# A change to a kernel

A Trainium2 kernel in raw Bass. Each change is traced through the code before it is run; then its result is given, and at the end why.

## The inputs

From the reference program:

~~~python
D_MODEL = 1024
BATCH = 1
SEQ = 512
DEPTH = 1
DEC_BATCH = 8
DEC_SEQ = 4
PAST_LEN = 2048
PAGE_SIZE = 128
N_HEADS = 8
HEAD_DIM = 64
D_ATTN = N_HEADS * HEAD_DIM
MOBA_BLOCK = 256
MOBA_TOPK = 3
Q_BLOCK = 128
N_GROUPS = 8
D_SGU = 512
GROUP_DIM = D_SGU // N_GROUPS
CHUNK = 128
N_BUCKETS = 32
MAX_DISTANCE = 128
EPS = 1e-6
LN_EPS = 1e-5
SPLIT_POINTS = (D_ATTN, 2 * D_ATTN, 3 * D_ATTN, 4 * D_ATTN, 4 * D_ATTN + D_SGU, 4 * D_ATTN + 2 * D_SGU, 4 * D_ATTN + 3 * D_SGU, 4 * D_ATTN + 3 * D_SGU + D_MODEL)
D_IN_PROJ = 4 * D_ATTN + 3 * D_SGU + 2 * D_MODEL
kernel_name = 'hybrid_moba_gmlp_decode_step'
_drawn_inputs = setup_inputs
def setup_inputs(seed: int = 0) -> dict:
    key = jax.random.key(seed)
    ks = jax.random.split(key, 18)
    n_pages = PAST_LEN // PAGE_SIZE
    n_used = DEC_BATCH * n_pages
    n_phys = (5 * n_used) // 4
    nrm = jax.random.normal
    f32 = jnp.float32
    x_prompt = nrm(ks[0], (BATCH, SEQ, D_MODEL), f32)
    x_sample = nrm(ks[1], (DEC_BATCH, DEC_SEQ, D_MODEL), f32)
    cache_k = nrm(ks[2], (DEPTH, n_phys, PAGE_SIZE, N_HEADS, HEAD_DIM), f32)
    cache_v = nrm(ks[3], (DEPTH, n_phys, PAGE_SIZE, N_HEADS, HEAD_DIM), f32)
    page_table = jax.random.permutation(ks[4], n_phys)[:n_used].reshape(DEC_BATCH, n_pages).astype(jnp.int32)
    rel_bias = 0.5 * nrm(ks[5], (N_BUCKETS, N_HEADS), f32)
    norm_g = 1.0 + 0.1 * nrm(ks[6], (DEPTH, D_MODEL), f32)
    w_in = nrm(ks[7], (DEPTH, D_MODEL, D_IN_PROJ), f32) * D_MODEL ** -0.5
    sgu_ln_g = 1.0 + 0.1 * nrm(ks[8], (DEPTH, D_SGU), f32)
    sgu_ln_b = 0.02 * nrm(ks[9], (DEPTH, D_SGU), f32)
    w_s = nrm(ks[10], (DEPTH, N_GROUPS, CHUNK, CHUNK), f32) * CHUNK ** -0.5
    b_s = 1.0 + 0.1 * nrm(ks[11], (DEPTH, N_GROUPS, CHUNK), f32)
    w_pa = nrm(ks[12], (DEPTH, D_ATTN, D_MODEL), f32) * D_ATTN ** -0.5
    w_pb = nrm(ks[13], (DEPTH, D_SGU, D_MODEL), f32) * D_SGU ** -0.5
    w_o = nrm(ks[14], (DEPTH, D_MODEL, D_MODEL), f32) * D_MODEL ** -0.5
    final_norm_g = 1.0 + 0.1 * nrm(ks[15], (D_MODEL,), f32)
    return {'x_prompt': x_prompt, 'x_sample': x_sample, 'cache_k': cache_k, 'cache_v': cache_v,
            'page_table': page_table, 'rel_bias': rel_bias, 'norm_g': norm_g, 'w_in': w_in,
            'sgu_ln_g': sgu_ln_g, 'sgu_ln_b': sgu_ln_b, 'w_s': w_s, 'b_s': b_s,
            'w_pa': w_pa, 'w_pb': w_pb, 'w_o': w_o, 'final_norm_g': final_norm_g}
def setup_inputs(seed=0):
    import zlib
    import numpy as np
    out = dict(_drawn_inputs(seed))
    spreads = {}
    factors = {'cache_k': 3.185, 'cache_v': 2.94, 'sgu_ln_b': 2.893, 'b_s': 2.74}
    for name, (base, spread) in spreads.items():
        noise = np.random.default_rng([zlib.crc32(name.encode()), seed]).standard_normal(out[name].shape)
        drawn = base * np.exp(spread * noise) if base else spread * noise
        out[name] = jnp.asarray(drawn.astype(out[name].dtype))
    for name, factor in factors.items():
        out[name] = (out[name] * factor).astype(out[name].dtype)
    return out
~~~

## The kernel

This version passes the check below. Parts that the changes do not touch are left out, as marked.

~~~python
import math
from contextlib import ExitStack
import numpy as np
import concourse.bass as bass
from concourse import mybir
F32 = mybir.dt.float32
F32R = mybir.dt.float32r
I32 = mybir.dt.int32
ALU = mybir.AluOpType
ACT = mybir.ActivationFunctionType
AX = mybir.AxisListType
P = 128
DM = 1024
SEQ = 512
NB = 8
TD = 4
NSR = NB * TD
ROWS = SEQ + NSR
HALF = ROWS // 2
KC = DM // P
NH = 8
HD = 64
DA = NH * HD
PAIRS = DA // P
PAST = 2048
PG = 128
NPG = PAST // PG
# ... lines 28 to 32 left out
LN_EPS = 1e-5
UNIT = 8.0
NEG = -1e30
N_IN = 44
N_QKV = 12
PER = 4
N_MIX = 8
N_OUT = 8
N_TILES = N_IN + N_MIX + N_OUT
GA, GU, GV, GB, GMA, GMB = 0, 4, 8, 12, 16, 24
# ... lines 43 to 56 left out
C_ID, C_OSEL, C_TRI = 0, 128, 160
# ... lines 58 to 60 left out
T_TRIL, T_REP, T_DIAG = 0, 128, 160
T_COLS = 192
GATE_STEPS = ([(kind, g0 + x) for g0 in (GV, GU) for kind in ("square", "gelu") for x in (0, 2)]
# ... lines 64 to 90 left out
def build(nc, x_p, x_s, cache_k, cache_v, page_table, rel_bias, norm_g, w_in, ln_g, ln_b, w_s, b_s, w_pa, w_pb,
          w_o, fin_g, cst, ini, sgc, y_p, y_s, k_p, v_p, k_s, v_s, sgu_s):
    with ExitStack() as ctx:
        base = (nc.sbuf_base + 31) // 32 * 32
        top = [base]
        def at(name, shape, dt, offset):
            t = nc.alloc_sbuf_tensor_at(name, shape, dt, offset=offset)
            return t
# ... lines 99 to 105 left out
        def sem(name):
            return ctx.enter_context(nc.semaphore(name))
        x_at = mark()
        XH = sb("XH", [P, KC, ROWS], F32R)
        XL = sb("XL", [P, KC, ROWS], F32R)
        WRAW = sb("WRAW", [P, 2, KC, 2 * P])
        WH = sb("WH", [P, 2, KC, P], F32R)
        WL = sb("WL", [P, 2, KC, P], F32R)
        kv_at = mark()
        KRAW = sb("KRAW", [P, 2, 4, DA])
        VRAW = sb("VRAW", [P, 2, 2, DA])
        KTH = sb("KTH", [P, 2, DA], F32R)
        KTL = sb("KTL", [P, 2, DA], F32R)
        VH = sb("VH", [P, 2, DA], F32R)
        VL = sb("VL", [P, 2, DA], F32R)
        g_at = mark()
        G = sb("G", [P, 32, ROWS])
        CST = sb("CST", [P, C_COLS])
# ... lines 124 to 133 left out
        AO = at("AO", [P, SEQ], F32, top[0] - 4 * DA)[64:128, :]
# ... lines 135 to 151 left out
        GATE = sb("GATE", [32, 8])
# ... lines 153 to 164 left out
        MS = sb("MS", [P, 8])
        RSTD = sb("RSTD", [P, 8])
        NHALF = sb("NHALF", [P, 1])
# ... lines 168 to 171 left out
        XR = at("XR", [P, 5, DM], F32, o); o += 5 * DM * 4
        GBC = at("GBC", [P, DM], F32, o); o += DM * 4
        JUNK = at("JUNK", [P, DM], F32, o); o += DM * 4
        TS = at("TS", [P, 4, ROWS], F32, o); o += 4 * ROWS * 4
        RS = at("RS", [P, 4, 4, P], F32, o); o += 4 * 4 * P * 4
        RSS = at("RSS", [NSR, 4, P], F32, o); o += 4 * P * 4
        INI = at("INI", [NBUCK, I_COLS], F32, o); o += I_COLS * 4
        TAB = at("TAB", [NBUCK, NH], F32, o); o += NH * 4
        TB = at("TB", [NBUCK, TD, 32], F32, o); o += TD * 32 * 4
        VEC = at("VEC", [NH, VLEN], F32, o); o += VLEN * 4
        assert o <= g_at + 32 * ROWS * 4
# ... lines 183 to 201 stand in the diff
        o = g_at + 8 * ROWS * 4
        FX = at("FX", [P, 5, DM], F32, o); o += 5 * DM * 4
        FG = at("FG", [P, DM], F32, o); o += DM * 4
        FJ = at("FJ", [P, DM], F32, o); o += DM * 4
        assert o <= g_at + 32 * ROWS * 4
        BK = [ctx.enter_context(nc.psum_tensor(f"BK{i}", [P, 512], F32)) for i in range(8)]
        KTP = [BK[2], BK[3]]
        SCB = [BK[4], BK[5]]
        PTP = BK[6][:].rearrange("p (g x) -> p g x", g=NPG)
        OUT = BK[7][0:64, :]
        OTP = BK[7][:, 0:32].rearrange("p (c x) -> p c x", c=PAIRS)
        LOC = BK[7][0:32, 64:96]
        PTLP = BK[7][0:32, 96:128]
        IDN = CST[:, C_ID:C_ID + P]
# ... lines 216 to 219 left out
        attn_d = nc.dram_tensor("attn_scratch", [NH, HD, SEQ], F32, kind="Internal").ap()
        skew_d = nc.dram_tensor("skew_scratch", [P, NH, P + VLEN], F32, kind="Internal").ap()
        x_ld = [sem(f"x_ld{r}") for r in range(5)]
        cst_ld, ini_ld, pt_ld, gbc_ld = sem("cst_ld"), sem("ini_ld"), sem("pt_ld"), sem("gbc_ld")
        w_ld = [sem("w_ld0"), sem("w_ld1")]
        k_ld = [sem("k_ld0"), sem("k_ld1")]
        v_ld = [sem("v_ld0"), sem("v_ld1")]
        ss_ok, ms_ok, rstd_ok, xn_ok = sem("ss_ok"), sem("ms_ok"), sem("rstd_ok"), sem("xn_ok")
        xt_pe, xt_hi, xt_lo = sem("xt_pe"), sem("xt_hi"), sem("xt_lo")
        tb_ok, tab_pe, tab_ok, vec_st = sem("tb_ok"), sem("tab_pe"), sem("tab_ok"), sem("vec_st")
        w_hi, w_lo, pj, pj_ev = sem("w_hi"), sem("w_lo"), sem("pj"), sem("pj_ev")
        rows_pe, rs_ev, smp_ok = sem("rows_pe"), sem("rs_ev"), sem("smp_ok")
        ts_st = [sem(f"ts_st{i}") for i in range(4)]
        rs_st = [sem(f"rs_st{i}") for i in range(4)]
        kt_pe, kth, ktl, qk_pe = sem("kt_pe"), sem("kth"), sem("ktl"), sem("qk_pe")
        vh, vl, pv_pe = sem("vh"), sem("vl"), sem("pv_pe")
        qc_ok, loc_pe, sc_ok, eb_ok, ex_ok = sem("qc_ok"), sem("loc_pe"), sem("sc_ok"), sem("eb_ok"), sem("ex_ok")
        ptt_pe, pth_ok, ptl_ok = sem("ptt_pe"), sem("pth_ok"), sem("ptl_ok")
        ots_ok, ot_ev = sem("ots_ok"), sem("ot_ev")
        dchain, pchain, zero_ok = sem("dchain"), sem("pchain"), sem("zero_ok")
        at_ld, qk_ld, av_ld, tp_ld, sgw_ld, ln_ld, bs_ld = (sem(n) for n in ("at_ld", "qk_ld", "av_ld", "tp_ld", "sgw_ld", "ln_ld", "bs_ld"))
        stg_hi, stg_lo = sem("stg_hi"), sem("stg_lo")
        aq_pe, am_ok, ae_ok, ap_ok, at_pe, ath_ok, atl_ok, av_pe, ao_ok = (sem(n) for n in (
            "aq_pe", "am_ok", "ae_ok", "ap_ok", "at_pe", "ath_ok", "atl_ok", "av_pe", "ao_ok"))
        ao_st = sem("ao_st")
        el_act, el_dve, m_ok, y_ok = sem("el_act"), sem("el_dve"), sem("m_ok"), sem("y_ok")
# ... lines 246 to 252 stand in the diff
            if not isinstance(v, int) or v > 0:
                eng.wait_ge(s, v)
        def w_need(m):
# ... lines 256 to 269 stand in the diff
                    sp.dma_start(WRAW[:, slot], w_o[0, :, c:c + 2 * P].rearrange("(k p) n -> p k n", p=P)).then_inc(w_ld[slot], 16)
            else:
                sp.dma_start(WRAW[:, slot], w_in[0, :, bass.ds(m * 2 * P, 2 * P)].rearrange("(k p) n -> p k n", p=P)).then_inc(w_ld[slot], 16)
        @block.sync
        def _(sp):
            for r in range(5):
                if r < 4:
                    sp.dma_start(XR[:, r, :], x_p[0, r * P:(r + 1) * P, :]).then_inc(x_ld[r], 16)
                else:
                    sp.dma_start(XR[0:NSR, r, :], x_s.rearrange("b t d -> (b t) d")).then_inc(x_ld[r], 16)
                if r == 0:
                    sp.dma_start(GBC[:], bass.AP(norm_g.tensor, norm_g.offset, [[0, P], [1, DM]])).then_inc(gbc_ld, 16)
# ... lines 282 to 293 left out
            def load_k(b, q):
                wait(sp, kt_pe, 16 * b + 4 * (q - 1))
                sp.load(k_regs, PTB[0:1, bass.ds(NPG * b + 4 * q, 4)])
                for j in range(4):
                    page = sp.snap(k_regs[j], min_val=0, max_val=cache_k.shape[1] - 1)
                    sp.dma_start(KRAW[:, q % 2, j, :], cache_k[0, bass.ds(page, 1)].rearrange("a p h d -> (a p) (h d)")).then_inc(k_ld[q % 2], 16)
            def load_v(b, q):
                sp.load(v_regs, PTB[0:1, bass.ds(NPG * b + 4 * q, 4)])
                for j in range(4):
                    if j % 2 == 0:
                        wait(sp, vl, 16 * b + 2 * (2 * q + j // 2 - 1))
                    page = sp.snap(v_regs[j], min_val=0, max_val=cache_v.shape[1] - 1)
                    sp.dma_start(VRAW[:, j // 2, j % 2, :], cache_v[0, bass.ds(page, 1)].rearrange("a p h d -> (a p) (h d)")).then_inc(v_ld[j // 2], 16)
            def store_head(a):
                sp.wait_ge(ao_ok, 4 * a + 4)
                sp.dma_start(attn_d[bass.ds(a, 1)].rearrange("a p n -> (a p) n"), AO).then_inc(ao_st, 16)
            def load_head(a):
                wait(sp, aq_pe, 4 * a)
                for x, src in enumerate((q_d, k_d)):
                    sp.dma_start(QKR[:, x, :], src[bass.ds(a, 1)].rearrange("a p n -> (a p) n")).then_inc(qk_ld, 16)
                wait(sp, am_ok, 4 * a)
                sp.dma_start(TPH[:], skew_d[:, bass.ds(a, 1), P - 1:P - 1 + 2 * P].rearrange("p a n -> p (a n)")).then_inc(tp_ld, 16)
                wait(sp, av_pe, 4 * a)
                sp.dma_start(AVR[:], v_p[0, 0].rearrange("(r p) h d -> p r h d", p=P)[:, :, bass.ds(a, 1), :].rearrange("p r a d -> p r (a d)")).then_inc(av_ld, 16)
            def sample(b, pv):
# ... lines 319 to 329 left out
                load_v(b, 0)
                if pv:
                    store_head(b - 1)
# ... lines 333 to 335 left out
                        sp.wait_ge(rs_st[i], 32 * 2)
                    sp.wait_ge(vec_st, 16)
                load_head(b)
            load_k(0, 0)
            sample(0, False)
            sample(1, True)
# ... lines 342 to 361 stand in the diff
                sp.dma_start(FX[:, r, :], x_p[0, r * P:(r + 1) * P, :]).then_inc(fx_ld, 16)
            sp.dma_start(FX[0:NSR, 4, :], x_s.rearrange("b t d -> (b t) d")).then_inc(fx_ld, 16)
            sp.dma_start(FG[:], bass.AP(fin_g.tensor, fin_g.offset, [[0, P], [1, DM]])).then_inc(fg_ld, 16)
            for r in range(5):
                sp.wait_ge(fy_ok, r + 1)
                if r < 4:
                    sp.dma_start(y_p[0, r * P:(r + 1) * P, :], FX[:, r, :]).then_inc(y_st, 16)
                else:
                    sp.dma_start(y_s.rearrange("b t d -> (b t) d"), FX[0:NSR, 4, :]).then_inc(y_st, 16)
# ... lines 371 to 373 left out
        def _(pe):
            mm = pe.matmul
            def half(n, par, h, XA=XH, XB=XL, read=None):
                if h == 0:
                    pe.wait_ge(w_lo, n + 1)
                wait(pe, pj_ev, 2 * n + h - 1 if read is None else read)
                cols = slice(h * HALF, (h + 1) * HALF)
                for k in range(KC):
# ... lines 382 to 384 left out
                    if k == KC - 1:
                        last.then_inc(pj, 1)
# ... lines 387 to 500 left out
            def sample(b, pv):
# ... lines 502 to 524 left out
                scores(LOC, [KSH[:, c, :] for c in range(PAIRS)], [KSL[:, c, :] for c in range(PAIRS)]).then_inc(loc_pe, 1)
                fill(REST - 16)
                pe.wait_ge(ex_ok, 2 * b + 1)
                if pv:
                    pe.wait_ge(ao_ok, 4 * b)
# ... lines 530 to 535 left out
                for p in range(8, NPG):
                    pe.transpose(PTP[:, p, :], SC[:, p * P:(p + 1) * P], IDN[0:32, 0:32])
                pe.transpose(PTLP, SC[:, NPG * P:NPG * P + 32], IDN[0:32, 0:32]).then_inc(ptt_pe, 1)
                fill(64)
            sample(0, False)
            with pe.Fori(1, NB) as b:
                sample(b, True)
            for p in range(NPG):
                a_turn(NH - 1, p)
# ... lines 545 to 594 stand in the diff
                wait(pe, h_ok, u - 3)
                for j in range(4):
                    last = pe.transpose(BK[4 + u % 4][0:n, j * P:(j + 1) * P], G[:, 4 * kk + j, r * P:r * P + n], IDN)
                last.then_inc(fr_pe, 1)
            pe.wait_ge(mx_lo, 2 * N_MIX)
            for j in range(N_OUT):
                n = N_IN + N_MIX + j
                run(half(n, n % 2, 0, MH, ML, 2 * (N_IN + j) - 1))
                if j == 4:
                    pe.wait_ge(pj_ev, 2 * (N_IN + j))
                    for u in range(5):
                        out_rows(u)
                run(half(n, n % 2, 1, MH, ML, 2 * (N_IN + j)))
            pe.wait_ge(pj_ev, 2 * (N_IN + N_OUT))
            for u in range(5, 10):
                out_rows(u)
        @block.scalar
        def _(act):
            def copy(o, i):
# ... lines 614 to 620 stand in the diff
                act.wait_ge(x_ld[r], 16)
                if r:
                    act.wait_ge(ss_ok, r)
                act.activation(JUNK[0:n], XR[0:n, r, :], ACT.Square, accum_out=SS[0:n, r:r + 1]).then_inc(ss_ok, 1)
            def x_hi(r):
                n = P if r < 4 else NSR
                for kk in range(2):
                    u = 2 * r + kk
                    act.wait_ge(xt_pe, u + 1)
                    copy(XH[:, 4 * kk:4 * kk + 4, r * P:r * P + n], BK[4 + u % 4][:, 0:4 * n].rearrange("p (k n) -> p k n", k=4)).then_inc(xt_hi, 1)
# ... lines 631 to 642 left out
            for n in range(N_QKV):
                for h in range(2):
                    act.wait_ge(pj, 2 * n + h + 1)
                    if h == 0 and n >= 4:
                        if n - 4 < 8:
                            act.wait_ge(ts_st[n % 4], 16 * ((n - 4) // 4 + 1))
                        wait(act, rows_pe, n - 4 - 4 + 1)
                        wait(act, smp_ok, min(n - 3, 8))
                    copy(TS[:, n % 4, h * HALF:(h + 1) * HALF], BK[h][:, 0:HALF]).then_inc(pj_ev, 1)
# ... lines 652 to 699 left out
            def sample(b, pv):
# ... lines 701 to 742 left out
                copy(PTL[:, 0:32], PTLP).then_inc(pth_ok, 1)
# ... lines 744 to 747 left out
            sample(NB - 1, True)
            def gate_step(s):
                kind, g0 = GATE_STEPS[s]
                gt = GT[:, s % 2]
                wait(act, el_dve, s - 1)
                if s == 0:
                    act.wait_ge(pj, 2 * N_IN)
                if kind == "square":
                    act.activation(gt, G[:, g0:g0 + 2, :], ACT.Square, scale=math.sqrt(0.044715)).then_inc(el_act, 1)
                elif kind == "gelu":
# ... lines 758 to 788 stand in the diff
            for r in range(5):
                n = P if r < 4 else NSR
                act.wait_ge(h_ok, 5 + r + 1)
                if r:
                    act.wait_ge(fss_ok, r)
                act.activation(FJ[0:n], FX[0:n, r, :], ACT.Square, accum_out=SS[0:n, r:r + 1]).then_inc(fss_ok, 1)
        @block.vector
        def _(dve):
            chain, loop_links, first_links = [0], [0], [0]
            def link(ins, b=None):
                ins.then_inc(dchain, 1)
                chain[0] += 1
                dve.wait_ge(dchain, chain[0] if b is None else (b - 1) * loop_links[0] + chain[0])
            def f32(t):
                return t.bitcast(F32)
            def split_lo(n, slot, side, par):
                dve.wait_ge(w_hi, n + 1)
                dve.tensor_tensor(WL[:, par], WRAW[:, slot, :, side * P:(side + 1) * P], f32(WH[:, par]), ALU.subtract).then_inc(w_lo, 1)
            dve.memset(TB[:], 0.0).then_inc(zero_ok, 1)
            dve.memset(NHALF[:], -0.5).then_inc(zero_ok, 1)
# ... lines 809 to 811 left out
            def mean_square(r):
                n = P if r < 4 else NSR
                dve.wait_ge(ss_ok, r + 1)
                dve.tensor_scalar(MS[0:n, r:r + 1], SS[0:n, r:r + 1], 1.0 / DM, EPS, ALU.mult, ALU.add).then_inc(ms_ok, 1)
# ... lines 816 to 822 left out
            def x_lo(r):
                n = P if r < 4 else NSR
                for kk in range(2):
                    u = 2 * r + kk
                    dve.wait_ge(xt_hi, u + 1)
                    dst = slice(r * P, r * P + n)
# ... lines 829 to 849 left out
            src = BK[3][0:32, 0:32]
# ... lines 851 to 865 left out
            for n in range(N_QKV):
                c = n % 4
                if n < 8:
                    dve.wait_ge(pj_ev, 2 * n + 2)
                    smp = TS[:, n % 4, SEQ:ROWS]
                    if n < 4:
                        for e in range(2):
                            rr = slice(e * HD, (e + 1) * HD)
# ... lines 874 to 890 left out
            def value_hi(b, p):
                q, i = p // 2, 16 * b + p
                if p % 2 == 0:
                    dve.wait_ge(v_ld[q % 2], 32 * (4 * b + q // 2 + 1))
                wait(dve, pv_pe, i - 1)
                dve.tensor_copy(VH[:, p % 2, :], VRAW[:, q % 2, p % 2, :]).then_inc(vh, 1)
# ... lines 897 to 899 left out
            def a_step(a, p, lb=None):
                i = p // 4
                n = (i + 1) * P
                bk = BK[6]
# ... lines 904 to 927 left out
            def out_sample(b):
                for e in range(2):
                    rr = slice(e * HD, (e + 1) * HD)
                    last = dve.tensor_copy(ATS[rr, :, bass.ds(TD * b, TD)], OTP[rr, :, 4 * e:4 * e + 4])
                last.then_inc(ot_ev, 1)
            def sample(b, pv):
# ... lines 934 to 959 left out
                ga = GATE[:]
# ... lines 961 to 971 left out
                dve.tensor_scalar(EB[:], SEL[:], NEGM[:], None, ALU.add).then_inc(eb_ok, 1)
# ... lines 973 to 980 left out
                dve.tensor_tensor(PT[:, :, 32:64], PTP, f32(PT[:, :, 0:32]), ALU.subtract)
                dve.tensor_tensor(PTL[:, 32:64], PTLP, f32(PTL[:, 0:32]), ALU.subtract).then_inc(ptl_ok, 1)
                if lb is not None:
                    assert chain[0] - first_links[0] == loop_links[0]
            sample(0, False)
            first_links[0] = chain[0]
            loop_links[0] = chain[0] - before_samples + 12
            with dve.Fori(1, NB) as b:
# ... lines 989 to 997 stand in the diff
                    dve.wait_ge(el_act, p + 1)
# ... lines 999 to 1081 stand in the diff
                dve.wait_ge(fr_pe, u + 1)
                if u == 0:
                    dve.wait_ge(fx_ld, 16 * 5)
                hx = FX[0:n, r, 512 * kk:512 * kk + 512]
                dve.scalar_tensor_tensor(out=hx, in0=BK[4 + u % 4][0:n, :], scalar=0.25, in1=hx, op0=ALU.mult, op1=ALU.add).then_inc(h_ok, 1)
            for j in range(N_OUT):
                n = N_IN + N_MIX + j + 2
# ... lines 1089 to 1095 left out
            for r in range(5):
                n = P if r < 4 else NSR
                dve.wait_ge(fss_ok, r + 1)
                dve.tensor_scalar(MS[0:n, r:r + 1], SS[0:n, r:r + 1], 1.0 / DM, EPS, ALU.mult, ALU.add).then_inc(fms_ok, 1)
            dve.wait_ge(fg_ld, 16)
            for r in range(5):
                n = P if r < 4 else NSR
                dve.wait_ge(frs_ok, r + 1)
                dve.scalar_tensor_tensor(out=FX[0:n, r, :], in0=FX[0:n, r, :], scalar=RSTD[0:n, r:r + 1], in1=FG[0:n], op0=ALU.mult,
                                         op1=ALU.mult).then_inc(fy_ok, 1)
        @block.gpsimd
        def _(pool):
            def f32(t):
                return t.bitcast(F32)
            pool.wait_ge(zero_ok, 4)
            for r in range(5):
                n = P if r < 4 else NSR
                pool.wait_ge(ms_ok, r + 1)
                pool.tensor_tensor(RSTD[0:n, r:r + 1], MS[0:n, r:r + 1], NHALF[0:n], ALU.pow).then_inc(rstd_ok, 1)
# ... lines 1115 to 1131 left out
            for n in range(N_QKV):
                c = n % 4
                if n < 8:
                    pool.wait_ge(pj_ev, 2 * n + 2)
                    pool.dma_start((q_d, k_d)[n // 4][2 * c:2 * c + 2].rearrange("e p n -> (e p) n"), TS[:, n % 4, 0:SEQ]).then_inc(ts_st[n % 4], 16)
# ... lines 1137 to 1140 left out
            def place_q(b):
                qc = QC[:]
                out = bass.AP(qc.tensor, qc.offset, [list(qc.ap[0]), [64 + 8, PAIRS], [32, 2], [1, 8]])
                pool.tensor_copy(out, Q16[:, :, bass.ds(b, 1), :].rearrange("p c a (w x) -> p c (a w) x", w=2)).then_inc(qc_ok, 1)
            place_q(0)
            def value_lo(b, p):
                pool.wait_ge(vh, 16 * b + p + 1)
                pool.tensor_tensor(VL[:, p % 2, :], VRAW[:, p // 2 % 2, p % 2, :], f32(VH[:, p % 2, :]), ALU.subtract).then_inc(vl, 1)
            def stage_lo(a):
                pool.wait_ge(stg_hi, 2 * a + 1)
                pool.wait_ge(qc_ok, a + 1 if isinstance(a, int) and a == NH - 1 else a + 2)
                wait(pool, vl, 16 * a)
                pool.tensor_tensor(QKL, QKR, f32(QKH), ALU.subtract).then_inc(stg_lo, 1)
                pool.wait_ge(stg_hi, 2 * a + 2)
                pool.wait_ge(stg_lo, 2 * a + 1)
                pool.tensor_tensor(AVL[:], AVR[:], f32(AVH[:]), ALU.subtract).then_inc(stg_lo, 1)
            def sample(b, pv):
                if pv:
                    for p in range(1, NPG):
                        value_lo(b - 1, p)
                if not (isinstance(b, int) and b == NB - 1):
                    pool.wait_ge(loc_pe, b + 1)
                    place_q(b + 1)
                stage_lo(b)
                value_lo(b, 0)
            sample(0, False)
# ... lines 1167 to 1184 stand in the diff
def kernel(**inputs):
    import concourse.bacc as _bacc
    from concourse.bass_utils import run_bass_kernel_spmd as _run
    nc = _bacc.Bacc("TRN2", target_bir_lowering=False, num_devices=1)
    arrays, args = {}, []
    named = [(n, np.ascontiguousarray(inputs[n])) for n in _INS]
    named += list(zip(("constants", "setup_constants", "gating_constants"), constants()))
# ... lines 1192 to 1199 left out
~~~

## The check

Each version is built for the chip and then run in the instruction-level simulator with its race detector on. The run must end, and the outputs must be finite and agree with the reference within bounds. A version can fail by a data race, a semaphore race, a deadlock, NaN or inf, wrong values, a read of memory that it has not written, or a refusal by the build. The simulator fills memory that was never written with NaN and refuses most reads of bytes that still belong to an earlier tile.

## Change 1, to the kernel above

~~~diff
--- before.py
+++ after.py
@@ -183,19 +183,17 @@
         GT = at("GT", [P, 2, 2, ROWS], F32, x_at)
         AT = at("AT", [P, PAIRS, SEQ], F32, x_at + 17408)
         BSB = at("BSB", [P, PAIRS, P], F32, x_at + 32768)
-        o = kv_at + 16384
-        WSR = at("WSR", [P, NH, P], F32, o); o += 4096
-        LNG = at("LNG", [P, DA], F32, o); o += 2048
-        LNB = at("LNB", [P, DA], F32, o); o += 2048
-        WST = at("WST", [P, NH, P], F32, o); o += 4096
-        SGC = at("SGC", [P, T_COLS], F32, o); o += T_COLS * 4
-        assert o <= kv_at + 32768
+        WSR = at("WSR", [P, NH, P], F32, kv_at + 24576)
+        WST = at("WST", [P, NH, P], F32, kv_at + 28672)
+        LNG = at("LNG", [P, DA], F32, x_at + 8704)
+        LNB = at("LNB", [P, DA], F32, x_at + 8704 + 2048)
         o = kv_at
         VN = at("VN", [P, 4, DA], F32, o); o += 8192
         VNS = at("VNS", [NSR, DA], F32, o); o += 2048
         TZ = at("TZ", [P, 2, PAIRS, P], F32, o); o += 4096
         WSB = at("WSB", [NSR, NH, NSR], F32, o); o += 1024
         BST = at("BST", [P, 2, 8], F32, o); o += 64
+        SGC = at("SGC", [P, T_COLS], F32, o); o += T_COLS * 4
         assert o <= kv_at + 16384
         MH = at("MH", [P, KC, ROWS], F32R, kv_at)
         ML = at("ML", [P, KC, ROWS], F32R, kv_at + 17408)
@@ -246,7 +244,7 @@
         wst_pe, wst_ok, wsb_pe, wsb_ok = sem("wst_pe"), sem("wst_ok"), sem("wsb_pe"), sem("wsb_ok")
         vr_pe, var_ok, vrs_ok, vn_ok, sgu_st = sem("vr_pe"), sem("var_ok"), sem("vrs_ok"), sem("vn_ok"), sem("sgu_st")
         z_pe, z_ev, y_hi, y_lo = sem("z_pe"), sem("z_ev"), sem("y_hi"), sem("y_lo")
-        mix_ok, mx_hi, mx_lo = sem("mix_ok"), sem("mx_hi"), sem("mx_lo")
+        mix_ok, mx_hi, mx_lo, ug_ok = sem("mix_ok"), sem("mx_hi"), sem("mx_lo"), sem("ug_ok")
         fx_ld, fg_ld, fr_pe, h_ok, fss_ok, fms_ok, frs_ok, fy_ok, y_st = (sem(n) for n in (
             "fx_ld", "fg_ld", "fr_pe", "h_ok", "fss_ok", "fms_ok", "frs_ok", "fy_ok", "y_st"))
         def wait(eng, s, v):
@@ -256,14 +254,23 @@
             if not isinstance(m, int):
                 return None
             return sum(32 if N_IN <= 2 * i < N_IN + N_MIX else 16 for i in range(m % 2, m + 1, 2))
+        def used(n):
+            if not isinstance(n, int) or n < N_IN:
+                return 2 * n + 2
+            return 2 * N_IN + 4 * min(n - N_IN + 1, N_MIX) + 2 * max(n - N_IN - N_MIX + 1, 0)
+        def unit(e):
+            t, x, h = e % 16 // 4, e % 4 // 2, e % 2
+            return e // 16, N_IN + e // 4, 4 * x, 4 * (t // 2) + 2 * x + t % 2, h
+        MBK = [BK[0], BK[1], BK[4], BK[5]]
         block = ctx.enter_context(nc.Block())
         def load_w(sp, m, slot, before):
             wait(sp, w_lo, before)
             if isinstance(m, int) and m >= N_IN // 2:
                 if m < (N_IN + N_MIX) // 2:
-                    c = (m - N_IN // 2) * 2 * P
-                    for k0, src in ((0, w_pa), (4, w_pb)):
-                        sp.dma_start(WRAW[:, slot, k0:k0 + 4, :],
+                    src = (w_pa, w_pb)[(m - N_IN // 2) // 2]
+                    for x in range(2):
+                        c = (m - N_IN // 2) % 2 * 4 * P + x * 2 * P
+                        sp.dma_start(WRAW[:, slot, 4 * x:4 * x + 4, :],
                                      src[0, :, c:c + 2 * P].rearrange("(k p) n -> p k n", p=P)).then_inc(w_ld[slot], 16)
                 else:
                     c = (m - (N_IN + N_MIX) // 2) * 2 * P
@@ -342,20 +349,23 @@
             with sp.Fori(2, NB - 1) as b:
                 sample(b, True)
             sample(NB - 1, True)
-            for q in range(1, 4):
-                load_v(NB - 1, q)
             sp.wait_ge(pj, 2 * N_IN)
+            sp.wait_ge(qk_pe, 16 * NB)
+            sp.dma_start(WSR[:], w_s[0].rearrange("g t s -> t g s")).then_inc(sgw_ld, 16)
+            sp.dma_start(SGC[:], sgc).then_inc(sgw_ld, 16)
+            load_v(NB - 1, 1)
+            sp.dma_start(LNG[:], bass.AP(ln_g.tensor, ln_g.offset, [[0, P], [1, DA]])).then_inc(ln_ld, 16)
+            sp.dma_start(LNB[:], bass.AP(ln_b.tensor, ln_b.offset, [[0, P], [1, DA]])).then_inc(ln_ld, 16)
+            load_w(sp, 23, 1, 44)
             for e in range(2):
                 sp.dma_start(BSB[e * HD:(e + 1) * HD], bass.AP(b_s.tensor, b_s.offset + e * P, [[0, HD], [2 * P, PAIRS], [1, P]])).then_inc(bs_ld, 16)
-            sp.wait_ge(vl, 16 * NB)
-            sp.dma_start(WSR[:], w_s[0].rearrange("g t s -> t g s")).then_inc(sgw_ld, 16)
-            sp.dma_start(SGC[:], sgc).then_inc(sgw_ld, 16)
-            sp.dma_start(LNG[:], bass.AP(ln_g.tensor, ln_g.offset, [[0, P], [1, DA]])).then_inc(ln_ld, 16)
-            sp.dma_start(LNB[:], bass.AP(ln_b.tensor, ln_b.offset, [[0, P], [1, DA]])).then_inc(ln_ld, 16)
-            store_head(NH - 1)
-            sp.wait_ge(ao_st, 16 * NH)
-            sp.dma_start(AT[:], attn_d.rearrange("(c e) p n -> (e p) c n", e=2)).then_inc(at_ld, 16)
-            for m in range(23, N_TILES // 2):
+            sp.wait_ge(ao_st, 16 * (NH - 1))
+            for e in range(2):
+                heads = attn_d.rearrange("(c e) p n -> e p c n", e=2)[e, :, 0:PAIRS - e, :]
+                sp.dma_start(AT[e * HD:(e + 1) * HD, 0:PAIRS - e, :], heads).then_inc(at_ld, 16)
+            load_v(NB - 1, 2)
+            load_v(NB - 1, 3)
+            for m in range(24, N_TILES // 2):
                 load_w(sp, m, m % 2, 2 * m - 2)
             sp.wait_ge(mx_lo, 2 * N_MIX)
             for r in range(4):
@@ -545,50 +555,67 @@
                 a_scores(NH - 1, p)
                 a_values(NH - 1, p)
                 value_page(NB - 1, p)
+                if p == 3:
+                    pe.wait_ge(sgw_ld, 32)
+                    for g in range(NH):
+                        last = pe.transpose(BK[2 + g // 4][:, g % 4 * P:(g % 4 + 1) * P], WSR[:, g, :], IDN)
+                    last.then_inc(wst_pe, 1)
+                if p == 5:
+                    pe.wait_ge(wst_ok, 1)
+                    rep = SGC[:, T_REP:T_REP + 32]
+                    mm(BK[2][0:32, 0:256], rep, bass.AP(WST[:].tensor, WST[:].offset, [list(WST[:].ap[0]), [P, NH], [0, NB], [1, TD]]),
+                       start=True, stop=True).then_inc(wsb_pe, 1)
+                if p >= 7 and p % 2 == 1:
+                    r = (p - 7) // 2
+                    n = P if r < 4 else NSR
+                    pe.wait_ge(el_dve, 4)
+                    wait(pe, vn_ok, r - 1)
+                    for c in range(PAIRS):
+                        last = pe.transpose(BK[4 + r % 2][0:n, c * P:(c + 1) * P], G[:, GV + c, r * P:r * P + n], IDN)
+                    last.then_inc(vr_pe, 1)
             pe.wait_ge(ots_ok, NB)
             turn_out().then_inc(loc_pe, 1)
-            pe.wait_ge(sgw_ld, 32)
-            for g in range(NH):
-                last = pe.transpose(BK[g // 4][:, g % 4 * P:(g % 4 + 1) * P], WSR[:, g, :], IDN)
-            last.then_inc(wst_pe, 1)
-            pe.wait_ge(el_dve, 4)
-            for r in range(5):
-                n = P if r < 4 else NSR
-                wait(pe, vn_ok, r - 1)
-                for c in range(PAIRS):
-                    last = pe.transpose(BK[2 + r % 2][0:n, c * P:(c + 1) * P], G[:, GV + c, r * P:r * P + n], IDN)
-                last.then_inc(vr_pe, 1)
-            pe.wait_ge(wst_ok, 1)
-            rep = SGC[:, T_REP:T_REP + 32]
-            mm(BK[4][0:32, 0:256], rep, bass.AP(WST[:].tensor, WST[:].offset, [list(WST[:].ap[0]), [P, NH], [0, NB], [1, TD]]), start=True, stop=True).then_inc(wsb_pe, 1)
-            pe.wait_ge(ao_ok, 4 * NH)
-            pe.wait_ge(ot_ev, NB)
-            for r in range(4):
+            def spatial(r):
                 pe.wait_ge(vn_ok, r + 1)
                 wait(pe, z_ev, r - 1)
+                if r == 0:
+                    pe.wait_ge(wsb_ok, 1)
                 for c in range(PAIRS):
-                    bk = BK[(6, 0)[r % 2] + c // 2]
-                    last = mm(bk[:, c % 2 * 256:c % 2 * 256 + 256], VN[:, r, c * P:(c + 1) * P], WST[:, 2 * c:2 * c + 2, :],
-                              start=True, stop=True, skip_group_check=True)
+                    for e in range(2):
+                        g = 2 * c + e
+                        last = mm(BK[2 + r % 2][e * HD:(e + 1) * HD, c * P:(c + 1) * P], VN[:, r, g * HD:(g + 1) * HD], WST[:, g, :],
+                                  start=True, stop=True, skip_group_check=True)
                 last.then_inc(z_pe, 1)
+            def mix(units):
+                for e in units:
+                    br, n, k0, j, h = unit(e)
+                    if e % 4 == 0:
+                        pe.wait_ge(w_lo, n + 1)
+                    if e < 4:
+                        pe.wait_ge(pj_ev, 2 * N_IN) if e < 2 else pe.wait_ge(vn_ok, 5)
+                    else:
+                        pe.wait_ge(mix_ok, e - 3)
+                    for k in range(4):
+                        for w, x in ((WH, XH), (WH, XL), (WL, XH)):
+                            last = mm(MBK[e % 4][:, 0:HALF], w[:, n % 2, k0 + k, :], x[:, 4 * br + k, h * HALF:(h + 1) * HALF],
+                                      start=(k == 0 and w is WH and x is XH), stop=(k == 3 and w is WL))
+                    last.then_inc(pj, 1)
+            spatial(0)
+            spatial(1)
+            pe.wait_ge(y_lo, 1)
+            mix(range(4))
+            spatial(2)
+            spatial(3)
+            pe.wait_ge(z_ev, 3)
             pe.wait_ge(vn_ok, 5)
-            pe.wait_ge(wsb_ok, 1)
-            for c in range(PAIRS):
-                last = mm(BK[5][:, c * 64:(c + 1) * 64], VNS[:, c * P:(c + 1) * P], WSB[:, 2 * c:2 * c + 2, :],
+            for g in range(NH):
+                e = g % 2
+                last = mm(BK[2][e * HD:(e + 1) * HD, g // 2 * 32:g // 2 * 32 + 32], VNS[:, g * HD:(g + 1) * HD], WSB[:, g, :],
                           start=True, stop=True, skip_group_check=True)
             last.then_inc(z_pe, 1)
+            mix(range(4, 16))
             pe.wait_ge(y_lo, 2)
-            for j in range(N_MIX):
-                n = N_IN + j
-                pe.wait_ge(w_lo, n + 1)
-                for h in range(2):
-                    wait(pe, mix_ok, 2 * j + h - 1)
-                    for br in range(2):
-                        for k in range(4 * br, 4 * br + 4):
-                            for w, x in ((WH, XH), (WH, XL), (WL, XH)):
-                                last = mm(BK[h + 2 * br][:, 0:HALF], w[:, n % 2, k, :], x[:, k, h * HALF:(h + 1) * HALF],
-                                          start=(k % 4 == 0 and w is WH and x is XH), stop=(k % 4 == 3 and w is WL))
-                    last.then_inc(pj, 1)
+            mix(range(16, 32))
             def out_rows(u):
                 kk, r = u // 5, u % 5
                 n = P if r < 4 else NSR
@@ -614,7 +641,7 @@
                 return act.activation(o, i, ACT.Copy)
             def split_hi(n, slot, side, par, need):
                 act.wait_ge(w_ld[slot], need)
-                wait(act, pj, 2 * n - 2)
+                wait(act, pj, used(n - 2))
                 copy(WH[:, par], WRAW[:, slot, :, side * P:(side + 1) * P]).then_inc(w_hi, 1)
             def squares(r):
                 n = P if r < 4 else NSR
@@ -758,31 +785,51 @@
                     act.activation(gt, gt, ACT.Tanh, scale=GELU_C).then_inc(el_act, 1)
                 else:
                     act.activation(gt, G[:, g0:g0 + 2, :], ACT.Tanh, scale=0.5).then_inc(el_act, 1)
+            def value_hi(p):
+                q = p // 2
+                if p % 2 == 0:
+                    act.wait_ge(v_ld[q % 2], 32 * (4 * (NB - 1) + q // 2 + 1))
+                if p == 1:
+                    act.wait_ge(vl, 16 * (NB - 1) + 1)
+                act.wait_ge(pv_pe, 16 * (NB - 1) + p - 1)
+                copy(VH[:, p % 2, :], VRAW[:, q % 2, p % 2, :]).then_inc(vh, 1)
             evac(NB - 1, 3, 1)
             split_loop(NB - 1, 5)
             for p in range(NPG):
+                if p + 1 < NPG:
+                    value_hi(p + 1)
                 a_step(NH - 1, p)
                 if p < len(GATE_STEPS):
                     gate_step(p)
             a_out(NH - 1, 3)
-            for v in range(8):
+            def tanh_gates(v):
                 g0 = GMA + v * 2
                 act.activation(G[:, g0:g0 + 2, :], G[:, g0:g0 + 2, :], ACT.Tanh, scale=0.5).then_inc(m_ok, 1)
+            for v in range(4):
+                tanh_gates(v)
             act.wait_ge(y_ok, 1)
             copy(XH[:, 0:4, :], G[:, GA:GA + 4, :]).then_inc(y_hi, 1)
+            for t in range(2):
+                tanh_gates(4 + 2 * t)
+                tanh_gates(5 + 2 * t)
+                n = N_IN + t + 2
+                split_hi(n, n // 2 % 2, n % 2, n % 2, w_need(n // 2))
             act.wait_ge(y_ok, 2)
             copy(XH[:, 4:8, :], G[:, GB:GB + 4, :]).then_inc(y_hi, 1)
+            for n in range(N_IN + 4, N_IN + 6):
+                split_hi(n, n // 2 % 2, n % 2, n % 2, w_need(n // 2))
             act.wait_ge(sgu_st, 16)
-            for j in range(N_MIX):
-                for h in range(2):
-                    act.wait_ge(mix_ok, 2 * j + h + 1)
-                    copy(MH[:, j, h * HALF:(h + 1) * HALF], G[:, GMA + j, h * HALF:(h + 1) * HALF]).then_inc(mx_hi, 1)
-                n = N_IN + j + 2
-                split_hi(n, n // 2 % 2, n % 2, n % 2, w_need(n // 2))
+            for e in range(16, 32):
+                br, n, k0, j, h = unit(e)
+                act.wait_ge(mix_ok, e + 1)
+                cs = slice(h * HALF, (h + 1) * HALF)
+                copy(MH[:, j, cs], G[:, GMA + j, cs]).then_inc(mx_hi, 1)
+                if e % 4 == 3:
+                    split_hi(n + 2, (n + 2) // 2 % 2, n % 2, n % 2, w_need((n + 2) // 2))
             for j in range(N_OUT):
                 n = N_IN + N_MIX + j
                 for h in range(2):
-                    act.wait_ge(pj, 2 * n + h + 1)
+                    act.wait_ge(pj, used(n - 1) + h + 1)
                     copy(G[:, j, h * HALF:(h + 1) * HALF], BK[h][:, 0:HALF]).then_inc(pj_ev, 1)
                 if j + 2 < N_OUT:
                     split_hi(n + 2, (n + 2) // 2 % 2, n % 2, n % 2, w_need((n + 2) // 2))
@@ -989,9 +1036,20 @@
                 sample(b, True)
             chain[0] = first_links[0] + loop_links[0] * (NB - 1)
             split_loop(NB - 1, 5)
+            def norm_rows(r):
+                n = P if r < 4 else NSR
+                bk = BK[4 + r % 2]
+                dst = VN[:, r, :] if r < 4 else VNS[:]
+                dve.wait_ge(vr_pe, r + 1)
+                if r == 0:
+                    dve.wait_ge(ln_ld, 32)
+                link(dve.bn_stats(BST[0:n, 0, 0:6], bk[0:n, :]))
+                link(dve.bn_aggr(BST[0:n, 1, 0:2], BST[0:n, 0, 0:6]))
+                dve.tensor_scalar(MS[0:n, r:r + 1], BST[0:n, 1, 1:2], 4.0 * LN_EPS, None, ALU.add).then_inc(var_ok, 1)
+                link(dve.scalar_tensor_tensor(out=dst, in0=bk[0:n, :], scalar=BST[0:n, 1, 0:1], in1=LNG[0:n], op0=ALU.subtract, op1=ALU.mult))
+                dve.wait_ge(vrs_ok, r + 1)
+                dve.scalar_tensor_tensor(out=dst, in0=dst, scalar=RSTD[0:n, r:r + 1], in1=LNB[0:n], op0=ALU.mult, op1=ALU.add).then_inc(vn_ok, 1)
             for p in range(NPG):
-                if p + 1 < NPG:
-                    value_hi(NB - 1, p + 1)
                 a_step(NH - 1, p)
                 if p < len(GATE_STEPS):
                     kind, g0 = GATE_STEPS[p]
@@ -999,83 +1057,96 @@
                     gx, gt = G[:, g0:g0 + 2, :], GT[:, p % 2]
                     dve.scalar_tensor_tensor(out=gt if kind == "square" else gx, in0=gt, scalar=1.0, in1=gx, op0=ALU.add,
                                              op1=ALU.mult).then_inc(el_dve, 1)
+                if p == 3:
+                    dve.wait_ge(wst_pe, 1)
+                    tr = SGC[:, T_TRIL:T_TRIL + P]
+                    trb = bass.AP(tr.tensor, tr.offset, [list(tr.ap[0]), [0, 4], [1, P]])
+                    for x in range(2):
+                        last = dve.tensor_tensor(WST[:, 4 * x:4 * x + 4, :], BK[2 + x][:].rearrange("p (g n) -> p g n", g=4), trb, ALU.mult)
+                    last.then_inc(wst_ok, 1)
+                if p == 5:
+                    dve.wait_ge(wsb_pe, 1)
+                    dg = SGC[0:32, T_DIAG:T_DIAG + 32]
+                    dve.tensor_tensor(WSB[:], BK[2][0:32, 0:256].rearrange("p (g n) -> p g n", g=NH),
+                                      bass.AP(dg.tensor, dg.offset, [list(dg.ap[0]), [0, NH], [1, 32]]), ALU.mult).then_inc(wsb_ok, 1)
+                if p >= 8 and p % 2 == 0:
+                    norm_rows((p - 8) // 2)
             scale_out(NB - 1)
-            dve.wait_ge(at_ld, 16)
+            dve.wait_ge(at_ld, 32)
             dve.wait_ge(el_dve, len(GATE_STEPS))
-            dve.tensor_tensor(G[:, GA:GA + 4, 0:SEQ], G[:, GA:GA + 4, 0:SEQ], AT[:], ALU.mult)
+            dve.tensor_tensor(G[:, GA:GA + 3, 0:SEQ], G[:, GA:GA + 3, 0:SEQ], AT[:, 0:3, :], ALU.mult)
+            dve.tensor_tensor(G[0:64, GA + 3, 0:SEQ], G[0:64, GA + 3, 0:SEQ], AT[0:64, 3, :], ALU.mult)
+            dve.wait_ge(ao_ok, 4 * NH)
+            dve.tensor_tensor(G[64:128, GA + 3, 0:SEQ], G[64:128, GA + 3, 0:SEQ], AO, ALU.mult)
             dve.wait_ge(loc_pe, NB + 1)
             out_sample(NB - 1)
             dve.wait_ge(ot_ev, NB)
             dve.tensor_tensor(G[:, GA:GA + 4, SEQ:ROWS], G[:, GA:GA + 4, SEQ:ROWS], ATS[:], ALU.mult).then_inc(y_ok, 1)
-            dve.wait_ge(wst_pe, 1)
-            dve.wait_ge(sgw_ld, 32)
-            tr = SGC[:, T_TRIL:T_TRIL + P]
-            trb = bass.AP(tr.tensor, tr.offset, [list(tr.ap[0]), [0, 4], [1, P]])
-            for x in range(2):
-                last = dve.tensor_tensor(WST[:, 4 * x:4 * x + 4, :], BK[x][:].rearrange("p (g n) -> p g n", g=4), trb, ALU.mult)
-            last.then_inc(wst_ok, 1)
-            dve.wait_ge(ln_ld, 32)
-            for r in range(5):
-                n = P if r < 4 else NSR
-                bk = BK[2 + r % 2]
-                dst = VN[:, r, :] if r < 4 else VNS[:]
-                dve.wait_ge(vr_pe, r + 1)
-                link(dve.bn_stats(BST[0:n, 0, 0:6], bk[0:n, :]))
-                link(dve.bn_aggr(BST[0:n, 1, 0:2], BST[0:n, 0, 0:6]))
-                dve.tensor_scalar(MS[0:n, r:r + 1], BST[0:n, 1, 1:2], 4.0 * LN_EPS, None, ALU.add).then_inc(var_ok, 1)
-                dve.wait_ge(vrs_ok, r + 1)
-                link(dve.tensor_scalar(dst, bk[0:n, :], BST[0:n, 1, 0:1], RSTD[0:n, r:r + 1], ALU.subtract, ALU.mult))
-                link(dve.tensor_tensor(dst, dst, LNG[0:n], ALU.mult))
-                dve.tensor_tensor(dst, dst, LNB[0:n], ALU.add).then_inc(vn_ok, 1)
-            dve.wait_ge(wsb_pe, 1)
-            dg = SGC[0:32, T_DIAG:T_DIAG + 32]
-            dve.tensor_tensor(WSB[:], BK[4][0:32, 0:256].rearrange("p (g n) -> p g n", g=NH),
-                              bass.AP(dg.tensor, dg.offset, [list(dg.ap[0]), [0, NH], [1, 32]]), ALU.mult).then_inc(wsb_ok, 1)
-            dve.wait_ge(bs_ld, 32)
-            dve.wait_ge(el_dve, len(GATE_STEPS))
-            for r in range(4):
-                dve.wait_ge(z_pe, r + 1)
-                tz = TZ[:, r % 2]
-                for e in range(2):
-                    rr = slice(e * HD, (e + 1) * HD)
-                    for x in range(2):
-                        bv = BK[(6, 0)[r % 2] + x][rr, :].rearrange("p (c e n) -> p c e n", c=2, e=2)[:, :, e, :]
-                        last = dve.tensor_tensor(tz[rr, 2 * x:2 * x + 2, :], bv, BSB[rr, 2 * x:2 * x + 2, :], ALU.add)
-                last.then_inc(z_ev, 1)
-                dve.wait_ge(z_ev, r + 1)
-                link(dve.tensor_tensor(tz, tz, G[:, GU:GU + 4, r * P:(r + 1) * P], ALU.mult))
-                gb = G[:, GB:GB + 4, r * P:(r + 1) * P]
-                link(dve.scalar_tensor_tensor(out=gb, in0=tz, scalar=0.5, in1=gb, op0=ALU.mult, op1=ALU.mult))
-            dve.wait_ge(z_pe, 5)
-            for e in range(2):
-                rr = slice(e * HD, (e + 1) * HD)
-                for c in range(PAIRS):
-                    bv = BK[5][rr, 64 * c + 32 * e:64 * c + 32 * e + 32].rearrange("p (b t) -> p b t", t=TD)
-                    bsv = BSB[rr, c, 0:TD]
-                    last = dve.tensor_tensor(TZ[rr, 0, c, 0:32].rearrange("p (b t) -> p b t", t=TD), bv,
-                                             bass.AP(bsv.tensor, bsv.offset, [list(bsv.ap[0]), [0, NB], [1, TD]]), ALU.add)
-            link(last)
-            link(dve.tensor_tensor(TZ[:, 0, :, 0:32], TZ[:, 0, :, 0:32], G[:, GU:GU + 4, SEQ:ROWS], ALU.mult))
-            gb = G[:, GB:GB + 4, SEQ:ROWS]
-            dve.scalar_tensor_tensor(out=gb, in0=TZ[:, 0, :, 0:32], scalar=0.5, in1=gb, op0=ALU.mult, op1=ALU.mult).then_inc(y_ok, 1)
-            for k in range(2):
+            norm_rows(4)
+            def y_low(k):
                 dve.wait_ge(y_hi, k + 1)
                 g0 = (GA, GB)[k]
                 dve.tensor_tensor(XL[:, 4 * k:4 * k + 4, :], G[:, g0:g0 + 4, :], f32(XH[:, 4 * k:4 * k + 4, :]), ALU.subtract).then_inc(y_lo, 1)
+            def spatial(r):
+                dve.wait_ge(z_pe, r + 1)
+                if r == 0:
+                    dve.wait_ge(bs_ld, 32)
+                    dve.wait_ge(ug_ok, 1)
+                if r < 4:
+                    tz, gb = TZ[:, r % 2], G[:, GB:GB + 4, r * P:(r + 1) * P]
+                    dve.tensor_tensor(tz, BK[2 + r % 2][:].rearrange("p (c n) -> p c n", c=PAIRS), BSB[:], ALU.add).then_inc(z_ev, 1)
+                    dve.wait_ge(z_ev, r + 1)
+                    dve.scalar_tensor_tensor(out=gb, in0=tz, scalar=0.5, in1=gb, op0=ALU.mult, op1=ALU.mult)
+                else:
+                    gb = G[:, GB:GB + 4, SEQ:ROWS]
+                    bsv = BSB[:, :, 0:TD]
+                    link(dve.tensor_tensor(TZ[:, 0, :, 0:32].rearrange("p c (b t) -> p c b t", t=TD),
+                                           BK[2][:, 0:128].rearrange("p (c b t) -> p c b t", c=PAIRS, t=TD),
+                                           bass.AP(bsv.tensor, bsv.offset, [list(bsv.ap[0]), [P, PAIRS], [0, NB], [1, TD]]), ALU.add))
+                    dve.scalar_tensor_tensor(out=gb, in0=TZ[:, 0, :, 0:32], scalar=0.5, in1=gb, op0=ALU.mult, op1=ALU.mult).then_inc(y_ok, 1)
+            def mixed(units):
+                for e in units:
+                    br, n, k0, j, h = unit(e)
+                    cs = slice(h * HALF, (h + 1) * HALF)
+                    dve.wait_ge(pj, 2 * N_IN + e + 1)
+                    g = G[:, (GMA, GMB)[br] + j, cs]
+                    last = dve.scalar_tensor_tensor(out=g, in0=g, scalar=1.0, in1=MBK[e % 4][:, 0:HALF], op0=ALU.add, op1=ALU.mult)
+                    if br == 0:
+                        last.then_inc(mix_ok, 1)
+                    else:
+                        link(last)
+                        ga = G[:, GMA + j, cs]
+                        dve.tensor_tensor(ga, ga, g, ALU.add).then_inc(mix_ok, 1)
+                        if e > 16:
+                            mix_low(e - 1)
+            def mix_low(e):
+                br, n, k0, j, h = unit(e)
+                cs = slice(h * HALF, (h + 1) * HALF)
+                dve.wait_ge(mx_hi, e - 16 + 1)
+                dve.tensor_tensor(ML[:, j, cs], G[:, GMA + j, cs], f32(MH[:, j, cs]), ALU.subtract).then_inc(mx_lo, 1)
+            def next_tile(n):
+                split_lo(n, n // 2 % 2, n % 2, n % 2)
+            y_low(0)
+            dve.wait_ge(m_ok, 4)
+            spatial(0)
+            spatial(1)
+            mixed(range(4))
+            next_tile(N_IN + 2)
+            spatial(2)
+            spatial(3)
+            mixed(range(4, 8))
+            next_tile(N_IN + 3)
+            spatial(4)
+            y_low(1)
+            for t in range(2, 4):
+                mixed(range(4 * t, 4 * t + 4))
+                next_tile(N_IN + t + 2)
             dve.wait_ge(m_ok, 8)
-            for j in range(N_MIX):
-                n = N_IN + j
-                for h in range(2):
-                    cs = slice(h * HALF, (h + 1) * HALF)
-                    dve.wait_ge(pj, 2 * n + h + 1)
-                    ga, gb = G[:, GMA + j, cs], G[:, GMB + j, cs]
-                    dve.scalar_tensor_tensor(out=ga, in0=ga, scalar=1.0, in1=BK[h][:, 0:HALF], op0=ALU.add, op1=ALU.mult)
-                    link(dve.scalar_tensor_tensor(out=gb, in0=gb, scalar=1.0, in1=BK[2 + h][:, 0:HALF], op0=ALU.add, op1=ALU.mult))
-                    dve.tensor_tensor(ga, ga, gb, ALU.add).then_inc(mix_ok, 1)
-                    dve.wait_ge(mx_hi, 2 * j + h + 1)
-                    dve.tensor_tensor(ML[:, j, cs], ga, f32(MH[:, j, cs]), ALU.subtract).then_inc(mx_lo, 1)
-                n += 2
-                split_lo(n, n // 2 % 2, n % 2, n % 2)
+            for t in range(4, 8):
+                mixed(range(4 * t, 4 * t + 4))
+                if t == 7:
+                    mix_low(31)
+                next_tile(N_IN + t + 2)
             def residual(u):
                 kk, r = u // 5, u % 5
                 n = P if r < 4 else NSR
@@ -1167,18 +1238,23 @@
             with pool.Fori(1, NB - 1) as b:
                 sample(b, True)
             sample(NB - 1, True)
+            def inverse_root(r, ready, done):
+                n = P if r < 4 else NSR
+                pool.wait_ge(ready, r + 1)
+                wait(pool, done, r)
+                pool.tensor_tensor(RSTD[0:n, r:r + 1], MS[0:n, r:r + 1], NHALF[0:n], ALU.pow).then_inc(done, 1)
             for p in range(1, NPG):
                 value_lo(NB - 1, p)
-            def inverse_root(ready, done):
-                for r in range(5):
-                    n = P if r < 4 else NSR
-                    pool.wait_ge(ready, r + 1)
-                    wait(pool, done, r)
-                    pool.tensor_tensor(RSTD[0:n, r:r + 1], MS[0:n, r:r + 1], NHALF[0:n], ALU.pow).then_inc(done, 1)
-            inverse_root(var_ok, vrs_ok)
+                if p >= 9 and p % 2 == 1:
+                    inverse_root((p - 9) // 2, var_ok, vrs_ok)
+            pool.wait_ge(el_dve, 10)
+            pool.tensor_tensor(G[:, GB:GB + 4, :], G[:, GB:GB + 4, :], G[:, GU:GU + 4, :], ALU.mult).then_inc(ug_ok, 1)
+            pool.wait_ge(ug_ok, 1)
+            inverse_root(4, var_ok, vrs_ok)
             pool.wait_ge(vn_ok, 5)
             pool.dma_start(sgu_s.rearrange("a b t d -> (a b t) d"), VNS[:]).then_inc(sgu_st, 16)
-            inverse_root(fms_ok, frs_ok)
+            for r in range(5):
+                inverse_root(r, fms_ok, frs_ok)
 _INS = ["x_prompt", "x_sample", "cache_k", "cache_v", "page_table", "rel_bias", "norm_g", "w_in", "sgu_ln_g", "sgu_ln_b",
         "w_s", "b_s", "w_pa", "w_pb", "w_o", "final_norm_g"]
 _OUTS = [(1, SEQ, DM), (NB, TD, DM), (1, 1, SEQ, NH, HD), (1, 1, SEQ, NH, HD), (1, NB, TD, NH, HD), (1, NB, TD, NH, HD), (1, NB, TD, DA)]
~~~

### Trace

1. The diff, in its order.
- Layout: `WSR` at kv_at+24576, `WST` at kv_at+28672, `LNG`/`LNB` at x_at+8704, and `SGC` after `BST` in the low kv area.
- Semaphore `ug_ok` is added, with helpers `used`, `unit` and `MBK` (banks 0, 1, 4, 5).
- `load_w`: each mix tile pair holds one of `w_pa`/`w_pb`, in two column blocks.
- SP tail: WSR/SGC come before `load_v(7,1)`, AT arrives in two DMAs for seven heads, and `store_head(7)` is gone.
- PE: the w_s transposes, the WSB matmul and the V transposes move into the page loop. `spatial` uses BK2/BK3, `mix` has 32 units.
- ACT: `value_hi` for pages 1..15, gates and splits reordered.
- DVE: `norm_rows` in the loop, AO used directly, new mix order.
- Pool: inverse roots in the loop, and GB*GU.

2. Bytes. KRAW is 16384, VRAW 8192, so KTH is kv_at+24576..28672 and KTL ends at 32768. WSR fills KTH exactly and WST fills KTL. SGC spans 15424..16192, inside KRAW. XH is 17408 bytes; GT takes 0..8704, LNG/LNB 8704..12800, all in XH. AT is in XL's first half (17408..26112) and BSB (32768..34816) in its second.

3. Can WSR or SGC land on live K data? SP has `sp.wait_ge(qk_pe, 16 * NB)`, 128, so the last score products have read KTH/KTL, and KRAW's transposes came before. WST is written by DVE after `wst_pe`, which follows `sgw_ld`, which follows that wait. DVE drops its own `sgw_ld` wait, but reaches SGC through PE's `sgw_ld, 32` and `wst_pe`; that order is transitive. LNG, BSB and AT come after `pj` 88, when XH/XL have been read.

4. V pages. DVE makes page 0 of sample 7 and ACT the rest. Could the two engines' `vh` increments mix? At p=1 ACT waits `vl` 113; Pool reaches 113 only after `vh` 113, so DVE's increment is first. The same chain carries the `v_ld` wait that covers page 1. For p=8, v_ld[0] needs 32*(28+3): groups q=0, 1, 2 of slot 0. SP's third group waits `vl` 118, pages 0..5, which has no need of page 8. VH[p%2] is freed by `pv_pe` 112+p-1, meaning page p-2 is done. These counts hold for p=15 as well.

5. Does an in-loop wait close a cycle? At p=3 PE waits `sgw_ld`, issued before SP's `vl` 114 wait. DVE p=3 waits for PE p=3's tail, and PE p=5 waits for `wst_ok` from it. V row tiles are transposed at PE p=7,9,11,13,15 and used at DVE p=8,10,12,14 and after the loop. At DVE p=8, `vrs_ok` 1 needs Pool after `value_lo(9)`, which needs ACT's `value_hi(9)` at the head of its p=8 turn and `pv_pe` 120, given by PE p=7 before its tail. Nothing in that chain needs DVE past p=8. PE's r=2 waits `vn_ok` 1 at p=11 and r=4 waits 3 at p=15; both come from earlier DVE turns. The bodies of `a_step` and `a_turn` are left out.

6. PSUM. BK2/3 are free of K transposes by step 3. The WSB product in BK2 waits `wst_ok`; `spatial(0)` waits `wsb_ok`; `spatial(2)` waits `z_ev` 1, (3) waits 2, and the sample product waits 3, each the last reader of its bank. BK4/5 alternate under `vn_ok, r - 1`. Units 0, 1 wait `pj_ev` 88 for BK0/1, units 2, 3 wait `vn_ok` 5 for BK4/5. From e=4, `mix_ok, e - 3` means unit e-4 has been read. First output tile: `mx_lo` 16 implies every unit was read.

7. Spatial values. Output rows e*64.. hold group 2c+e over columns c*128, start 64 being a legal column tile. BSB has that layout, so the whole-bank add matches. Each product is alone with start=True; as the Trainium skill's PSUM page says, first_mm clears bits and not data, so a neighbour's finished values stay. The sample add has three free dims, and its bias AP [P,4],[0,8],[1,4] matches c b t. The LayerNorm form (x-mean)*g*rstd+b is equal to the old one, with `link` between dependent steps.

8. Mix mapping. m=22 loads w_pa columns 0..255 into k 0..3 and 256..511 into k 4..7. Tile 44 takes j=0, 2; tile 45 j=1, 3; `unit` gives 4*(t//2)+2x+t%2, the same. m=23 starts at 512: j=4, 6 and 5, 7. m=24, 25 repeat with w_pb. Two DMAs each keep `w_need` at 32. Each unit's 4 chunks use x rows 4*br+k. e=31 gives br 1, tile 51, j=7, h=1.

9. Ring of the mix phase. Split 46 waits `used(44)`=92, units 0..3; split 47 waits 96. PE goes units 0..3, spatial 2, 3, sample, units 4..15. DVE goes mixed 0..3, tile 46, spatial 2, 3, mixed 4..7, tile 47, spatial 4, then y_low(1). ACT reaches `y_ok` 2 after split 47, which needs only unit 7. Splits 48, 49 wait 100 and 104, units up to 15, before `y_lo` 2 matters. For e=16..31, ACT copies on mix_ok e+1, while DVE's `mix_low(e-1)` runs one behind; e=19 splits tile 50 at pj 108. The last, `mix_low(31)`, waits mx_hi 16. Out tile 52 evacuates at 121, and PE's total after the mix is 120. No cycle.

10. Overwrites. XH chunks 4..7 cover LNG after `y_ok` 2, past all norms. XL 4..7 covers BSB after spatial 4. MH covers VN/VNS/TZ/WSB: ACT waits `sgu_st` 16 and mix_ok 17, after `z_pe` 5. GT is overwritten by XH 0..3 after `y_ok` 1, past all gate steps.

11. Attention output. `ao_st` 112 is seven stores, heads 0..6. AT rows e=0 get heads 0,2,4,6 and e=1 heads 1,3,5. DVE multiplies chunks 0..2 whole, then rows 0:64 of chunk 3; rows 64:128 use AO after `ao_ok` 32. Both SBUF inputs there start at partition 64. AT[64:128, 3] is never read, so its missing load is harmless.

12. GB*GU. Pool waits `el_dve` 10, after GV and GU in steps 0..7. Are the two GB steps 8 and 9? The continuation of GATE_STEPS is left out; were GA first, Pool would race with DVE and ACT on GB. The count suits GB before GA. DVE's consumer waits `ug_ok`. Gates: `m_ok` 4 covers GMA and 8 covers GMB before e=16.

13. Weighing. The printed lines show no fault. The riskiest new access is Pool's in-place product on GB, closed by `pool.wait_ge(el_dve, 10)` if the unseen order is GB first; next is WSR over KTH, closed by `qk_pe` 128. The forecast is a pass, with the remaining doubt on the unseen gate order and attention helpers.

Verdict before the run: it passes the check (chance of passing: 77 in 100).

### Result

The version passed the check.

## Why change 1 passed

A near version failed with a semaphore race:

~~~text
SemaphoreRace: Activation (I-5220) increments semaphore 145:vh from 113 to 114 and is not ordered after Pool (I-6648)'s wait for it >= 113, which can be met by DVE (I-6045) (incremented it to 113) and also by this update: on hardware the wait may pass after either.
~~~

From that version to this one:

~~~diff
--- before.py
+++ after.py
@@ -790,4 +790,6 @@
                 if p % 2 == 0:
                     act.wait_ge(v_ld[q % 2], 32 * (4 * (NB - 1) + q // 2 + 1))
+                if p == 1:
+                    act.wait_ge(vl, 16 * (NB - 1) + 1)
                 act.wait_ge(pv_pe, 16 * (NB - 1) + p - 1)
                 copy(VH[:, p % 2, :], VRAW[:, q % 2, p % 2, :]).then_inc(vh, 1)
~~~

The delicate point is the hand-over of the V split from DVE to ACT inside one counter. DVE makes page 0 of sample 7 and raises `vh` from 112 to 113; `value_hi(1)` on ACT raises it again. Pool's `value_lo` for page 0 waits `vh` 113, meaning page 0 of `VH`.

In the near version ACT's page 1 had only `pv_pe` 112, met once sample 6's values are done. The message reports that its increment is not ordered after Pool's wait and could itself meet that wait. The message names that triple: Activation's 113 to 114, Pool's wait for 113, DVE's increment to 113. Had ACT come first, Pool could subtract a `VH` page not yet written (not run). Page 1 also has no `v_ld` wait of its own on ACT.

The added lines make ACT wait `vl` 113. Pool raises `vl` to 113 only after its wait on `vh` 113, which then only DVE can have met. DVE had waited `v_ld[0]`, so page 1 has landed too. Later pages have a single incrementer, ACT, in queue order.

The deciding rule is the message's: a wait must not be reachable by an update from another engine that is ordered neither after the wait nor after the increments the wait counts. The overview page supports it: engines run in parallel and synchronize only through semaphores.

The trace in hindsight. The forecast was right. Step 4 decided it: it asked whether the two engines' `vh` increments could mix and closed that with ACT's wait for `vl` 113, the very lines the near version lacked. It also saw that the chain carries the load wait for page 1.

The counts recompute: `vl` 118, `pv_pe` 120, `used(44)` 92, `pj` 121 for tile 52, SGC at 15424..16192.

Step 5 rested on left-out bodies of `a_step` and `a_turn`, and step 12 on the unprinted end of `GATE_STEPS`. The clean run makes GB in steps 8 and 9 likely and shows no deadlock in the simulator; it settles nothing about the chip.

To carry over. When a producer's work moves partway through a sequence to another engine but keeps the same semaphore, check that the new engine's first increment is ordered after the old engine's last one or after the consumer's wait for it, and that data-load waits the old engine held still reach the new one.
